# A change to a kernel

A Trainium2 kernel in Tile for eight cores. Each change is traced through the code before it is run; then its result is given, and at the end why.

## The inputs

From the reference program:

~~~python
D_MODEL = 1024
BATCH = 1
SEQ = 1024
DEPTH = 2
EXPAND = 2
D_INNER = EXPAND * D_MODEL
N_HEADS = 8
HEAD_QK = D_MODEL // N_HEADS
HEAD_V = D_INNER // N_HEADS
QK_W = N_HEADS * HEAD_QK
CONV_K = 4
CHUNK = 64
NORM_EPS = 1e-6
N_MIXERS = 2
N_GDN = (DEPTH + 1) // 2
N_MLSTM = DEPTH // 2
GDN_IN = 2 * QK_W + 2 * D_INNER + 2 * N_HEADS
MLSTM_IN = 2 * QK_W + 3 * D_INNER + 2 * N_HEADS
kernel_name = 'hybrid_gdn_mlstm_interleaved'
_drawn_inputs = setup_float32
def setup_float32(seed: int = 0) -> dict:
    key = jax.random.key(0)
    ks = jax.random.split(key, 16)
    nrm = jax.random.normal
    x = nrm(ks[0], (BATCH, SEQ, D_MODEL), jnp.float32)
    norm_w = 1.0 + 0.02 * nrm(ks[1], (DEPTH, D_MODEL), jnp.float32)
    final_norm_w = 1.0 + 0.02 * nrm(ks[2], (D_MODEL,), jnp.float32)
    gdn_w_in = nrm(ks[3], (N_GDN, D_MODEL, GDN_IN), jnp.float32) * D_MODEL ** -0.5
    gdn_conv_w = nrm(ks[4], (N_GDN, CONV_K, 2 * QK_W + D_INNER), jnp.float32) * CONV_K ** -0.5
    gdn_a_log = jnp.log(jax.random.uniform(ks[5], (N_GDN, N_HEADS), jnp.float32, 1.0, 16.0))
    dt = jnp.exp(jax.random.uniform(ks[6], (N_GDN, N_HEADS), jnp.float32, jnp.log(1e-3), jnp.log(1e-1)))
    gdn_dt_bias = dt + jnp.log(-jnp.expm1(-dt))
    gdn_norm_w = 1.0 + 0.02 * nrm(ks[7], (N_GDN, HEAD_V), jnp.float32)
    gdn_w_out = nrm(ks[8], (N_GDN, D_INNER, D_MODEL), jnp.float32) * D_INNER ** -0.5
    mlstm_w_in = nrm(ks[9], (N_MLSTM, D_MODEL, MLSTM_IN), jnp.float32) * D_MODEL ** -0.5
    mlstm_conv_w = nrm(ks[10], (N_MLSTM, CONV_K, 2 * QK_W), jnp.float32) * CONV_K ** -0.5
    mlstm_i_bias = 0.1 * nrm(ks[11], (N_MLSTM, N_HEADS), jnp.float32)
    mlstm_f_bias = jnp.linspace(3.0, 6.0, N_HEADS, dtype=jnp.float32)[None, :] + 0.1 * nrm(ks[12], (N_MLSTM, N_HEADS), jnp.float32)
    mlstm_norm_w = 1.0 + 0.02 * nrm(ks[13], (N_MLSTM, HEAD_V), jnp.float32)
    mlstm_w_out = nrm(ks[14], (N_MLSTM, D_INNER, D_MODEL), jnp.float32) * D_INNER ** -0.5
    return {'x': x, 'norm_w': norm_w, 'final_norm_w': final_norm_w,
            'gdn_w_in': gdn_w_in, 'gdn_conv_w': gdn_conv_w, 'gdn_a_log': gdn_a_log, 'gdn_dt_bias': gdn_dt_bias,
            'gdn_norm_w': gdn_norm_w, 'gdn_w_out': gdn_w_out,
            'mlstm_w_in': mlstm_w_in, 'mlstm_conv_w': mlstm_conv_w, 'mlstm_i_bias': mlstm_i_bias,
            'mlstm_f_bias': mlstm_f_bias, 'mlstm_norm_w': mlstm_norm_w, 'mlstm_w_out': mlstm_w_out}
def setup_float32(seed=0):
    import zlib
    import numpy as np
    out = dict(_drawn_inputs(seed))
    spreads = {}
    factors = {'final_norm_w': 7.719, 'gdn_norm_w': 5.015, 'mlstm_i_bias': 64.0, 'mlstm_norm_w': 33.368}
    for name, (base, spread) in spreads.items():
        noise = np.random.default_rng([zlib.crc32(name.encode()), seed]).standard_normal(out[name].shape)
        drawn = base * np.exp(spread * noise) if base else spread * noise
        out[name] = __import__('jax').numpy.asarray(drawn.astype(out[name].dtype))
    for name, factor in factors.items():
        out[name] = (out[name] * factor).astype(out[name].dtype)
    return out
def setup_inputs():
    return {k: jnp.asarray(v).astype(jnp.bfloat16) for k, v in setup_float32(0).items()}
~~~

## The kernel

This version passes the check below.

~~~python
from concourse import mybir
import concourse.bass as bass
import numpy as np
import ml_dtypes
BF = mybir.dt.bfloat16
F32 = mybir.dt.float32
I32 = mybir.dt.int32
ACT = mybir.ActivationFunctionType
OP = mybir.AluOpType
LV = [1, 2, 4, 8, 16, 32, 64]
EPS = 1e-6
QS = 128.0 ** -0.5
LN2 = 0.6931471805599453
def input_shard_spec():
    return {}
def _consts():
    ident = np.eye(128, dtype=np.float32)
    masks = np.zeros((128, 7, 64), np.float32)
    i = np.arange(128)
    for l, b in enumerate(LV):
        c = np.arange(64)
        masks[:, l, :] = ((i[:, None] // (2 * b)) == (c[None, :] // b)) & (((i[:, None] // b) % 2) == 1)
    cb = np.concatenate([ident, masks.reshape(128, 448)], 1).astype(ml_dtypes.bfloat16)
    U = np.triu(np.ones((128, 128), np.float32))
    PS = (i[:, None] % 64 == i[None, :] % 64).astype(np.float32)
    cf = np.concatenate([ident, U, PS], 1).astype(np.float32)
    return cb, cf
def kernel(tc, ins, outs):
    nc = tc.nc
    G = [list(range(8))]
    V, S, P, T = nc.vector, nc.scalar, nc.gpsimd, nc.tensor
    cbn, cfn = _consts()
    cb_d = nc.inline_tensor(cbn, name="cb_d")
    cf_d = nc.inline_tensor(cfn, name="cf_d")
    pid = nc.sync.partition_id()
    with tc.sbuf_pool(name="k", bufs=1) as kp, tc.sbuf_pool(name="w", bufs=2) as wp, \
            tc.psum_pool(name="ps", bufs=1) as pp_:
        def pj(shape=(128, 512), dt=F32, name="pj"):
            return pp_.tile(list(shape), dt, name=name, tag="pj", bufs=2)
        def mm(shape, dt=F32, name="mm"):
            return pp_.tile(list(shape), dt, name=name, tag="mm", bufs=1)
        def iv(shape, dt=F32, name="iv"):
            return pp_.tile(list(shape), dt, name=name, tag="iv", bufs=2)
        def ob(shape, dt=F32, name="ob"):
            return pp_.tile(list(shape), dt, name=name, tag="ob", bufs=1)
        def act(out, in_, f, bias=0.0, scale=1.0, accum_out=None):
            S.activation(out=out, in_=in_, func=f, bias=bias, scale=scale, accum_out=accum_out)
        x = ins["x"]
        xt = [kp.tile([128, 1024], BF, name=f"xt{c}", tag="xt", bufs=4) for c in range(8)]
        w1d = ins["gdn_w_in"][0].rearrange("(k p) n -> p k n", p=128)
        w2d = ins["mlstm_w_in"][0].rearrange("(k p) n -> p k n", p=128)
        w1qkv = kp.tile([128, 8, 512], BF, name="w1qkv")
        w1z = kp.tile([128, 8, 256], BF, name="w1z")
        w1g = kp.tile([128, 8, 2], BF, name="w1g")
        w2z = kp.tile([128, 8, 258], BF, name="w2z")
        w2qk = kp.tile([128, 8, 256], BF, name="w2qk")
        wo1 = [kp.tile([128, 4, 1024], BF, name=f"wo1{i}", tag="wo", bufs=4) for i in range(4)]
        cb = kp.tile([128, 576], BF, name="cb")
        cf = kp.tile([128, 384], F32, name="cf")
        rowsA = kp.tile([20, 128], BF, name="rowsA")
        rowsB = kp.tile([24, 128], BF, name="rowsB")
        grow = kp.tile([1, 4], BF, name="grow")
        frow = kp.tile([128, 512], BF, name="frow")
        xr = [kp.tile([128, 512], BF, name=f"xr{h}") for h in range(2)]
        D = nc.sync.dma_start
        S.dma_start(out=cb[:], in_=cb_d[:, :])
        for c in range(4):
            D(out=xt[c][:], in_=x[0, c * 128:(c + 1) * 128, :])
        P.dma_start(out=rowsA[0:16, :], in_=ins["norm_w"].rearrange("l (k p) -> (l k) p", p=128))
        P.dma_start(out=rowsA[16:18, :], in_=ins["gdn_norm_w"][0].rearrange("(k p) -> k p", p=128))
        P.dma_start(out=rowsA[18:20, :], in_=ins["mlstm_norm_w"][0].rearrange("(k p) -> k p", p=128))
        cw1 = ins["gdn_conv_w"][0]
        cw2 = ins["mlstm_conv_w"][0]
        for n, key in enumerate(("gdn_a_log", "gdn_dt_bias", "mlstm_i_bias", "mlstm_f_bias")):
            D(out=grow[:, n:n + 1], in_=ins[key][0:1, bass.ds(pid, 1)])
        D(out=w1qkv[:, :, 128:256], in_=w1d[:, :, bass.ds(pid * 128 + 1024, 128)])
        with nc.allow_non_contiguous_dma(reason="gate columns"):
            D(out=w1g[:, :, 0:1], in_=w1d[:, :, bass.ds(pid + 6144, 1)], allow_slow_non_contiguous=True)
            D(out=w1g[:, :, 1:2], in_=w1d[:, :, bass.ds(pid + 6152, 1)], allow_slow_non_contiguous=True)
        D(out=cf[:], in_=cf_d[:, :])
        D(out=rowsB[0:8, :], in_=cw1[:, 0:2048].rearrange("t (m c) -> m t c", m=2)[:, :, bass.ds(pid * 128, 128)])
        D(out=rowsB[8:16, :], in_=cw1[:, bass.ds(pid * 256 + 2048, 256)].rearrange("t (m c) -> m t c", m=2))
        D(out=w1qkv[:, :, 0:128], in_=w1d[:, :, bass.ds(pid * 128, 128)])
        D(out=rowsB[16:24, :], in_=cw2[:, 0:2048].rearrange("t (m c) -> m t c", m=2)[:, :, bass.ds(pid * 128, 128)])
        D(out=w1qkv[:, :, 256:512], in_=w1d[:, :, bass.ds(pid * 256 + 2048, 256)])
        D(out=w1z[:], in_=w1d[:, :, bass.ds(pid * 256 + 4096, 256)])
        for c in range(4, 8):
            D(out=xt[c][:], in_=x[0, c * 128:(c + 1) * 128, :])
        for h in range(2):
            for ch in range(2):
                D(out=xr[h][64 * ch:64 * ch + 64, :],
                  in_=x[0, :, ch * 512:(ch + 1) * 512][bass.ds(pid * 64 + h * 512, 64), :])
        wod1 = ins["gdn_w_out"][0].rearrange("(k p) n -> p k n", p=128)
        wod2 = ins["mlstm_w_out"][0].rearrange("(k p) n -> p k n", p=128)
        for kk in range(4):
            D(out=wo1[kk][:], in_=wod1[:, 4 * kk:4 * kk + 4, :])
        D(out=w2qk[:, :, 0:128], in_=w2d[:, :, bass.ds(pid * 128, 128)])
        D(out=w2qk[:, :, 128:256], in_=w2d[:, :, bass.ds(pid * 128 + 1024, 128)])
        D(out=w2z[:, :, 0:256], in_=w2d[:, :, bass.ds(pid * 256 + 6144, 256)])
        with nc.allow_non_contiguous_dma(reason="gate columns"):
            D(out=w2z[:, :, 256:257], in_=w2d[:, :, bass.ds(pid + 8192, 1)], allow_slow_non_contiguous=True)
            D(out=w2z[:, :, 257:258], in_=w2d[:, :, bass.ds(pid + 8200, 1)], allow_slow_non_contiguous=True)
        fw = ins["final_norm_w"]
        for ch in range(2):
            D(out=frow[64 * ch:64 * ch + 64, :],
              in_=fw[ch * 512:(ch + 1) * 512].partition_broadcast(64))
        ident = cb[:, 0:128]
        masks = cb[:, 128:576]
        identf = cf[:, 0:128]
        U = cf[:, 128:256]
        PS = cf[:, 256:384]
        ones = kp.tile([128, 1], BF, name="ones")
        onesf = kp.tile([128, 128], F32, name="onesf")
        lnc = kp.tile([128, 1], F32, name="lnc")
        V.memset(ones[:], 1.0)
        V.memset(onesf[:], 1.0)
        V.memset(lnc[:], float(np.log(0.25 * QS)))
        Xb = []
        for l in range(7):
            t = kp.tile([128, 512], BF, name=f"Xb{l}")
            P.tensor_copy(out=t[:].rearrange("p (c i) -> p c i", c=4), in_=ident.unsqueeze(1).broadcast_to([128, 4, 128]))
            Xb.append(t)
        Sg = kp.tile([128, 5, 256], BF, name="Sg")
        P.memset(Sg[:, 0, :], 0.0)
        Sm = kp.tile([128, 3, 257], BF, name="Sm")
        P.memset(Sm[:, 0, :], 0.0)
        vaug = [kp.tile([128, 4, 257], BF, name=f"vaug{h}") for h in range(2)]
        for h in range(2):
            P.memset(vaug[h][:, :, 256:257], 1.0)
        mcar = kp.tile([1, 1], F32, name="mcar")
        V.memset(mcar[:], 0.0)
        uid = [0]
        def sm(n, dt=F32):
            uid[0] += 1
            return kp.tile([128, n], dt, name=f"sm{uid[0]}")
        def tt(out, a, b, op, e=None):
            (e or V).tensor_tensor(out=out, in0=a, in1=b, op=op)
        def ts(out, a, s1, s2, o0, o1, e=None):
            (e or V).tensor_scalar(out=out, in0=a, scalar1=s1, scalar2=s2, op0=o0, op1=o1)
        def stt(out, a, s, b, o0, o1, accum_out=None):
            V.scalar_tensor_tensor(out=out, in0=a, scalar=s, in1=b, op0=o0, op1=o1, accum_out=accum_out)
        def rsqrt(xin, n, steps=2):
            ti, y, a = sm(n, I32), sm(n), sm(n)
            V.tensor_scalar(out=ti[:], in0=xin.bitcast(I32), scalar1=1, scalar2=None,
                            op0=OP.logical_shift_right)
            V.tensor_scalar(out=y[:].bitcast(I32), in0=ti[:], scalar1=-1, scalar2=1597463007,
                            op0=OP.mult, op1=OP.add)
            for _ in range(steps):
                stt(a[:], y[:], -0.5, y[:], OP.mult, OP.mult)
                tt(a[:], a[:], xin, OP.mult)
                stt(y[:], a[:], 1.5, y[:], OP.add, OP.mult)
            return y[:]
        def log1pexp_negabs(y, n):
            ab, u, l, e, p = sm(n), sm(n), sm(n), sm(n), sm(n)
            stt(ab[:], y, -1.0, y, OP.mult, OP.min)
            act(u[:], ab[:], ACT.Exp)
            ts(l[:], u[:], LN2 - 1.0, 1.0, OP.mult, OP.add)
            tt(l[:], l[:], u[:], OP.mult)
            for _ in range(2):
                act(e[:], l[:], ACT.Exp, scale=-1.0)
                stt(p[:], u[:], 1.0, e[:], OP.add, OP.mult)
                stt(l[:], l[:], -1.0, p[:], OP.add, OP.add)
            return l[:]
        colsA = kp.tile([128, 20], F32, name="colsA")
        colsB = kp.tile([128, 24], F32, name="colsB")
        prA = mm([128, 20], BF)
        T.transpose(prA[:], rowsA[:], ident[0:20, 0:20])
        V.tensor_copy(out=colsA[:], in_=prA[:])
        onesrow = kp.tile([1, 128], BF, name="onesrow")
        V.memset(onesrow[:], 1.0)
        hn = kp.tile([128, 4], F32, name="hn")
        V.tensor_scalar(out=hn[:, 0:2], in0=colsA[:, 16:18], scalar1=0.5, scalar2=None, op0=OP.mult)
        V.tensor_scalar(out=hn[:, 2:4], in0=colsA[:, 18:20], scalar1=0.25, scalar2=None, op0=OP.mult)
        dg = kp.tile([128, 24, 128], BF, name="dg")
        def gate_consts():
            pg = mm([128, 4])
            T.matmul(pg[:], onesrow[:], grow[:], start=True, stop=True)
            V.tensor_copy(out=gb[:], in_=pg[:])
            act(nea[:], gb[:, 0:1], ACT.Exp)
            V.tensor_scalar(out=nea[:], in0=nea[:], scalar1=-1.0, scalar2=None, op0=OP.mult)
        def conv_consts():
            prB = mm([128, 24], BF)
            T.transpose(prB[:], rowsB[:], ident[0:24, 0:24])
            V.tensor_copy(out=colsB[:], in_=prB[:])
            for n in list(range(4, 8)) + list(range(0, 4)) + list(range(8, 24)):
                P.tensor_scalar(out=dg[:, n, :], in0=ident, scalar1=colsB[:, n:n + 1], scalar2=0.0, op0=OP.mult, op1=OP.add)
        gb = kp.tile([128, 4], F32, name="gb")
        nea = kp.tile([128, 1], F32, name="nea")
        W2 = {}
        def load2():
            w2vo = kp.tile([128, 8, 512], BF, name="w2vo")
            W2["vo"] = w2vo
            D(out=w2vo[:, :, 0:256], in_=w2d[:, :, bass.ds(pid * 256 + 2048, 256)])
            D(out=w2vo[:, :, 256:512], in_=w2d[:, :, bass.ds(pid * 256 + 4096, 256)])
        def load_wo2():
            wo2 = [kp.tile([128, 4, 1024], BF, name=f"wo2{i}", tag="wo", bufs=4) for i in range(4)]
            W2["wo"] = wo2
            for kk in range(4):
                D(out=wo2[kk][:], in_=wod2[:, 4 * kk:4 * kk + 4, :])
        hT1 = kp.tile([128, 8, 1024], BF, name="hT1")
        rbs, r4s, rhs_ = [], [], []
        def x_stage(hf):
            ssq = sm(4)
            for c in range(4):
                h = wp.tile([128, 1024], BF, name="hx", tag=("sqk", "vT")[c % 2], bufs=1)
                if c % 2:
                    stt(h[:], xt[4 * hf + c][:], 1.0, xt[4 * hf + c][:], OP.mult, OP.mult, accum_out=ssq[:, c:c + 1])
                else:
                    act(h[:], xt[4 * hf + c][:], ACT.Square, accum_out=ssq[:, c:c + 1])
            for k2 in range(4):
                ph = pj([128, 2, 512], BF)
                for k1 in range(2):
                    k = 2 * k2 + k1
                    for c in range(4):
                        T.transpose(ph[:, k1, c * 128:(c + 1) * 128], xt[4 * hf + c][:, k * 128:(k + 1) * 128], ident)
                for k1 in range(2):
                    k = 2 * k2 + k1
                    o = hT1[:, k, hf * 512:(hf + 1) * 512]
                    if k1 == 0:
                        act(o, ph[:, k1, :], ACT.Copy, scale=colsA[:, k:k + 1])
                    else:
                        V.tensor_scalar(out=o, in0=ph[:, k1, :], scalar1=colsA[:, k:k + 1], scalar2=None, op0=OP.mult)
            v = sm(4)
            ts(v[:], ssq[:], 1.0 / 1024, EPS, OP.mult, OP.add)
            r4 = rsqrt(v[:], 4)
            r4s.append(r4)
            rh = sm(4)
            V.tensor_scalar(out=rh[:], in0=r4, scalar1=0.5, scalar2=None, op0=OP.mult)
            rhs_.append(rh)
        def rstd_rows(hf):
            r4 = r4s[hf]
            pr = mm([128, 4, 128])
            for c in range(4):
                T.matmul(pr[:, c, :], r4[:, c:c + 1].to_broadcast([128, 128]), identf, start=True, stop=True)
            rb = wp.tile([128, 512], F32, name="rb", tag="rb", bufs=1)
            S.copy(out=rb[:], in_=pr[:].rearrange("p c i -> p (c i)"))
            rbs.append(rb)
        def conv_silu(pre, m, dgi, hf, out):
            pc = pj()
            for t in range(4):
                T.matmul(pc[:], dg[:, dgi * 4 + t, :], pre[:, m, t:t + 512],
                         start=(t == 0), stop=(t == 3))
            th = wp.tile([128, 512], BF, name="th", tag="th")
            act(th[:], pc[:], ACT.Tanh, scale=0.5)
            stt(out, th[:], 1.0, pc[:], OP.add, OP.mult)
        pres = [kp.tile([128, n, 515], BF, name=f"pre{i}", tag="pre", bufs=2) for i, n in ((0, 4), (1, 4))]
        def mk_pre(i):
            if i >= 2:
                pres.append(kp.tile([128, 2, 515], BF, name=f"pre{i}", tag="pre", bufs=2))
            if i % 2 == 0:
                P.memset(pres[i][:, :, 0:3], 0.0)
            else:
                V.tensor_copy(out=pres[i][:, :, 0:3], in_=pres[i - 1][:, :, 512:515])
            return pres[i]
        hT2 = [kp.tile([128, 8, 8, 64], BF, name=f"hT2{h}") for h in range(2)]
        snd = [kp.tile([128, 8, 2, 64], BF, name=f"snd{h}", tag="snd", bufs=2) for h in range(4)]
        rcv = [kp.tile([128, 8, 2, 64], BF, name=f"rcv{h}") for h in range(2)] * 2
        h2T = [kp.tile([128, 512], BF, name=f"h2T{h}", tag="h2T", bufs=2) for h in range(2)]
        on = [kp.tile([128, 512], BF, name=f"on{h}", tag="h2T", bufs=2) for h in range(2)]
        og = [hT1[:, 4 * h:4 * h + 4, :].rearrange("p a (b f) -> p (a b) f", b=2) for h in range(2)]
        x1 = [kp.tile([128, 512], F32, name=f"x1{h}") for h in range(2)]
        def gdn(hf, cc):
            hs = slice(hf * 512, hf * 512 + 512)
            qk = wp.tile([128, 2, 512], BF, name="qk", tag="qk")
            vT = wp.tile([128, 2, 512], BF, name="vT", tag="vT", bufs=1)
            def proj1(m):
                pp = pj()
                for k in range(8):
                    T.matmul(pp[:], w1qkv[:, k, m * 128:(m + 1) * 128], hT1[:, k, hs], start=(k == 0), stop=(k == 7))
                tt(pre1[:, m, 3:515], pp[:], rbs[hf][:], OP.mult)
            zs = wp.tile([128, 4, 256], BF, name="zs", tag="zs")
            gt = sm(8)
            gtv = gt[:].rearrange("p (c g) -> p c g", g=2)
            pgt = mm([128, 8])
            for c in range(4):
                for k in range(8):
                    T.matmul(pgt[:, 2 * c:2 * c + 2], hT1[:, k, hf * 512 + c * 128:hf * 512 + (c + 1) * 128], w1g[:, k, :],
                             start=(k == 0), stop=(k == 7))
            tt(gtv, pgt[:].rearrange("p (c g) -> p c g", g=2), r4s[hf].unsqueeze(2).broadcast_to([128, 4, 2]), OP.mult)
            if hf == 0:
                gate_consts()
            rstd_rows(hf)
            if hf == 0:
                conv_consts()
            def zproj():
                for c in range(4):
                    pz = pj([128, 256])
                    for k in range(8):
                        T.matmul(pz[:], hT1[:, k, hf * 512 + c * 128:hf * 512 + (c + 1) * 128], w1z[:, k, :],
                                 start=(k == 0), stop=(k == 7))
                    th = wp.tile([128, 256], BF, name="thz", tag="thz", bufs=1)
                    act(th[:], pz[:], ACT.Tanh, scale=rhs_[hf][:, c:c + 1])
                    stt(zs[:, c, :], th[:], 1.0, pz[:], OP.add, OP.mult)
            pre1 = mk_pre(hf)
            proj1(1)
            proj1(0)
            y, g, beta = sm(4), sm(4), sm(4)
            V.tensor_scalar(out=y[:], in0=gtv[:, :, 0], scalar1=gb[:, 1:2], scalar2=None, op0=OP.add)
            l = log1pexp_negabs(y[:], 4)
            stt(g[:], y[:], 0.0, l, OP.max, OP.add)
            V.tensor_scalar(out=g[:], in0=g[:], scalar1=nea[:], scalar2=None, op0=OP.mult)
            act(beta[:], gtv[:, :, 1], ACT.Tanh, scale=0.5)
            ts(beta[:], beta[:], 0.5, 0.5, OP.mult, OP.add)
            pgc = mm([128, 8])
            T.matmul(pgc[:, 0:4], U, g[:], start=True, stop=True)
            T.matmul(pgc[:, 4:8], onesf[:], g[:], start=True, stop=True)
            gc = sm(8)
            V.tensor_copy(out=gc[:], in_=pgc[:])
            gtot = gc[:, 4:8]
            ngc, egc, egt, ekd = sm(4), sm(4), sm(4), sm(4)
            V.tensor_scalar(out=ngc[:], in0=gc[:, 0:4], scalar1=-1.0, scalar2=None, op0=OP.mult)
            act(egc[:], gc[:, 0:4], ACT.Exp)
            act(egt[:], gtot, ACT.Exp)
            tt(ekd[:], gtot, gc[:, 0:4], OP.subtract)
            act(ekd[:], ekd[:], ACT.Exp)
            prb = mm([128, 4, 128])
            for c in range(4):
                T.matmul(prb[:, c, :], g[:, c:c + 1].to_broadcast([128, 128]), U, start=True, stop=True)
            egb = wp.tile([128, 512], BF, name="egb", tag="egb", bufs=1)
            act(egb[:], prb[:].rearrange("p c i -> p (c i)"), ACT.Exp)
            E = wp.tile([128, 4, 128], BF, name="E", tag="E", bufs=1)
            dif = wp.tile([128, 4, 128], F32, name="dif", tag="dif", bufs=1)
            for c in range(4):
                V.tensor_scalar(out=dif[:, c, :], in0=prb[:, c, :], scalar1=ngc[:, c:c + 1], scalar2=0.0,
                                op0=OP.add, op1=OP.min)
            act(E[:], dif[:], ACT.Exp)
            P.affine_select(out=E[:], in_=E[:], pattern=[[0, 4], [1, 128]], compare_op=OP.is_ge, fill=0.0,
                            base=0, channel_multiplier=-1)
            for m in (1, 0):
                conv_silu(pre1, m, m, hf, qk[:, m, :])
            sq = wp.tile([128, 2, 512], BF, name="sqk", tag="sqk", bufs=1)
            act(sq[:], qk[:], ACT.Square)
            pq = mm([128, 8])
            for m in range(2):
                for c in range(4):
                    T.matmul(pq[:, m * 4 + c:m * 4 + c + 1], sq[:, m, c * 128:(c + 1) * 128], ones[:], start=True, stop=True)
            v8 = sm(8)
            ts(v8[:], pq[:], 0.25, EPS, OP.mult, OP.add)
            r8 = rsqrt(v8[:], 8)
            rq, rk = sm(4), sm(4)
            V.tensor_scalar(out=rq[:], in0=r8[:, 0:4], scalar1=0.5 * QS, scalar2=None, op0=OP.mult)
            V.tensor_scalar(out=rk[:], in0=r8[:, 4:8], scalar1=0.5, scalar2=None, op0=OP.mult)
            Dc, hb, kbc, kdc = sm(4), sm(4), sm(4), sm(4)
            tt(Dc[:], beta[:], rk[:], OP.mult)
            V.tensor_scalar(out=hb[:], in0=beta[:], scalar1=0.5, scalar2=None, op0=OP.mult)
            tt(kbc[:], Dc[:], egc[:], OP.mult)
            tt(kdc[:], rk[:], ekd[:], OP.mult)
            dm = wp.tile([128, 7, 4, 64], BF, name="dm", tag="dm", bufs=1)
            mk = masks.rearrange("p (l c) -> p l c", l=7)
            for c in range(4):
                P.tensor_scalar(out=dm[:, :, c, :], in0=mk, scalar1=Dc[:, c:c + 1], scalar2=-1.0, op0=OP.mult, op1=OP.mult)
            qg = wp.tile([128, 512], BF, name="qg", tag="qg")
            tt(qg[:], qk[:, 0, :], egb[:], OP.mult)
            AB = wp.tile([128, 4, 2, 128], BF, name="AB", tag="AB")
            for c2 in range(2):
                pk = mm([128, 2, 2, 128])
                for c1 in range(2):
                    c = 2 * c2 + c1
                    T.matmul(pk[:, c1, :, :], qk[:, 1, c * 128:(c + 1) * 128], qk[:, :, c * 128:(c + 1) * 128], start=True, stop=True)
                for c1 in range(2):
                    c = 2 * c2 + c1
                    stt(AB[:, c, :, :], pk[:, c1, :, :], rk[:, c:c + 1],
                        E[:, c, :].unsqueeze(1).broadcast_to([128, 2, 128]), OP.mult, OP.mult)
            yield
            Tm = wp.tile([128, 4, 128], BF, name="Tm", tag="Tm", bufs=1)
            Vm = wp.tile([128, 4, 128], BF, name="Vm", tag="Vm")
            idb = ident.unsqueeze(1).broadcast_to([128, 4, 128])
            P.tensor_copy(out=Tm[:], in_=idb)
            P.tensor_copy(out=Vm[:], in_=idb)
            pA = iv([128, 2, 4, 64], name="pA")
            pB = iv([128, 4, 64], name="pB")
            for l, b in enumerate(LV):
                yield
                ev = lambda t: t.rearrange("p c (n two b) -> p c two n b", two=2, b=b)
                fl = lambda t: t.rearrange("p c i -> p (c i)").rearrange("p (m two b) -> p two m b", two=2, b=b)
                ml = lambda t: t.rearrange("p c (n b) -> p (c n) b", b=b)
                for c in range(4):
                    T.matmul(pA[:, 0, c, :], AB[:, c, 1, :], ev(Tm[:])[:, c, 0], start=True, stop=True)
                xe = Xb[l][:].rearrange("p (m two b) -> p two m b", two=2, b=b)
                tt(xe[:, 0], ml(pA[:, 0]), ml(dm[:, l, :, :]), OP.mult)
                if b != 64:
                    xc = Xb[l][:].rearrange("p (c n two b) -> p c two n b", c=4, two=2, b=b)
                    T.matmul(pB[:], ident, fl(Tm[:])[:, 0], start=True, stop=False, skip_group_check=True)
                    for c in range(4):
                        T.matmul(pB[:, c, :], Vm[:, c, :], xc[:, c, 0], start=False, stop=(c == 3), skip_group_check=True)
                for c in range(4):
                    T.matmul(pA[:, 1, c, :], Xb[l][:, c * 128:(c + 1) * 128], ev(Vm[:])[:, c, 1], start=True, stop=True)
                if b != 64:
                    S.copy(out=fl(Tm[:])[:, 0], in_=ml(pB[:]))
                S.copy(out=fl(Vm[:])[:, 1], in_=ml(pA[:, 1]))
            yield
            for m in (2, 3):
                proj1(m)
            for m in (2, 3):
                conv_silu(pre1, m, m, hf, vT[:, m - 2, :])
            vk = wp.tile([128, 4, 384], BF, name="vk", tag="vk")
            vb, kb = vk[:, :, 0:256], vk[:, :, 256:384]
            kd = wp.tile([128, 4, 128], BF, name="kd", tag="kd")
            for c2 in range(2):
                pt = mm([128, 2, 3, 128], BF)
                for c1 in range(2):
                    c = 2 * c2 + c1
                    cs = slice(c * 128, (c + 1) * 128)
                    T.transpose(pt[:, c1, 0, :], qk[:, 1, cs], ident)
                    T.transpose(pt[:, c1, 1, :], vT[:, 0, cs], ident)
                    T.transpose(pt[:, c1, 2, :], vT[:, 1, cs], ident)
                for c1 in range(2):
                    c = 2 * c2 + c1
                    act(kb[:, c, :], pt[:, c1, 0, :], ACT.Copy, scale=kbc[:, c:c + 1])
                    V.tensor_scalar(out=kd[:, c, :], in0=pt[:, c1, 0, :], scalar1=kdc[:, c:c + 1], scalar2=None, op0=OP.mult)
                    act(vb[:, c, :], pt[:, c1, 1:3, :].rearrange("p a b -> p (a b)"), ACT.Copy, scale=hb[:, c:c + 1])
            uw = wp.tile([128, 4, 384], BF, name="uw", tag="uw", bufs=1)
            MT = wp.tile([128, 4, 128], BF, name="MT", tag="MT", bufs=1)
            for c in range(4):
                pu = iv([128, 384])
                T.matmul(pu[:], Vm[:, c, :], vk[:, c, :], start=True, stop=True)
                S.copy(out=uw[:, c, :], in_=pu[:])
            pM = iv([128, 4, 128])
            for c in range(4):
                T.matmul(pM[:, c, :], uw[:, c, 256:384], kd[:, c, :], start=True, stop=True)
            for c in range(4):
                stt(MT[:, c, :], ident, egt[:, c:c + 1], pM[:, c, :], OP.mult, OP.subtract)
            pw = iv([128, 4, 128])
            for c in range(4):
                T.matmul(pw[:, c, :], kb[:, c, :], Vm[:, c, :], start=True, stop=True)
            nwk = wp.tile([128, 4, 128], BF, name="nwk", tag="nwk")
            S.mul(out=nwk[:], in_=pw[:], mul=-1.0)
            zproj()
            yield
            ossq = sm(4)
            oz = wp.tile([128, 4, 256], BF, name="oz", tag="oz", bufs=1)
            for c in range(4):
                gci = 4 * hf + c
                pS = pp_.tile([128, 256], F32, name="pS", tag="ch")
                T.matmul(pS[:], kd[:, c, :], uw[:, c, 0:256], start=True, stop=False)
                T.matmul(pS[:], MT[:, c, :], Sg[:, gci % 5, :], start=False, stop=True)
                V.tensor_copy(out=Sg[:, (gci + 1) % 5, :], in_=pS[:])
            for c in range(4):
                yield
                gci = 4 * hf + c
                pw2 = iv([128, 256], name="pw2")
                T.matmul(pw2[:], Vm[:, c, :], vb[:, c, :], start=True, stop=False)
                T.matmul(pw2[:], nwk[:, c, :], Sg[:, gci % 5, :], start=False, stop=True)
                w = wp.tile([128, 256], BF, name="w", tag="w")
                S.copy(out=w[:], in_=pw2[:])
                po = pp_.tile([128, 256], F32, name="po", tag="o")
                T.matmul(po[:], qg[:, c * 128:(c + 1) * 128], Sg[:, gci % 5, :], start=True, stop=False)
                T.matmul(po[:], AB[:, c, 0, :], w[:], start=False, stop=True)
                js = wp.tile([128, 256], BF, name="js", tag="js", bufs=1)
                act(js[:], po[:], ACT.Square, accum_out=ossq[:, c:c + 1])
                tt(oz[:, c, :], po[:], zs[:, c, :], OP.mult)
            yield
            v4, s2 = sm(4), sm(4)
            tt(s2[:], rq[:], rq[:], OP.mult)
            stt(v4[:], ossq[:], 1.0 / 256, s2[:], OP.mult, OP.mult)
            V.tensor_scalar(out=v4[:], in0=v4[:], scalar1=EPS, scalar2=None, op0=OP.add)
            r4 = rsqrt(v4[:], 4)
            sc = sm(4)
            tt(sc[:], r4, rq[:], OP.mult)
            tt(sc[:], sc[:], r4s[hf], OP.mult)
            send_out(oz, sc, hn[:, 0:2], hf)
            yield
        def send_out(oz, sc, ncol, xi):
            for c in range(4):
                V.tensor_scalar(out=oz[:, c, :], in0=oz[:, c, :], scalar1=sc[:, c:c + 1], scalar2=None, op0=OP.mult)
            pt = ob([128, 2, 4, 128], BF)
            for c in range(4):
                for e in range(2):
                    T.transpose(pt[:, e, c, :], oz[:, c, e * 128:(e + 1) * 128], ident)
            for e in range(2):
                src = pt[:, e, :, :].rearrange("p c t -> p (c t)").rearrange("p (s t) -> p s t", t=64)
                if e == 0:
                    act(snd[xi][:, :, e, :], src, ACT.Copy, scale=ncol[:, 0:1])
                else:
                    V.tensor_scalar(out=snd[xi][:, :, e, :], in0=src, scalar1=ncol[:, 1:2], scalar2=None, op0=OP.mult)
            n = cc.remote_dma_broadcast_einops(rcv[xi][:].rearrange("p r e t -> p r (e t)"),
                                               snd[xi][:].rearrange("p r e t -> p r (e t)"),
                                               remote_sem=cc.sems[xi], rearrange="R p S f -> S p R f")
            cc.wait_inc(cc.sems[xi], n, acquire=[rcv[xi][:]])
        def outproj(hf, wo, xi, resid, cc):
            py = ob([128, 512])
            for k in range(16):
                for ch in range(2):
                    last = T.matmul(py[64 * ch:64 * ch + 64, :], rcv[xi][:, k // 2, k % 2, :],
                             wo[k // 4][:, k % 4, ch * 512:(ch + 1) * 512],
                             start=(k == 0), stop=(k == 15), tile_position=(0, 64 * ch), skip_group_check=True)
            xo = x1[hf]
            tt(xo[:], py[:], resid, OP.add)
            ss = sm(1)
            js = wp.tile([128, 512], BF, name="js2", tag="h2", bufs=1)
            act(js[:], xo[:], ACT.Square, accum_out=ss[:])
            pp = ob([128, 1])
            T.matmul(pp[:], PS, ss[:], start=True, stop=True)
            v = sm(1)
            ts(v[:], pp[:], 1.0 / 1024, EPS, OP.mult, OP.add)
            return xo, rsqrt(v[:], 1), last
        def gather_h(hf, xo, r, cc):
            h2 = wp.tile([128, 512], BF, name="h2", tag="h2", bufs=1)
            V.tensor_scalar(out=h2[:], in0=xo[:], scalar1=r, scalar2=None, op0=OP.mult)
            pt = ob([128, 4, 2, 64], BF)
            for j in range(4):
                T.transpose(pt[:, j, :, :].rearrange("p a b -> p (a b)"), h2[:, j * 128:(j + 1) * 128], ident)
            mine = h2T[hf][:].rearrange("p (a j t) -> p a j t", a=2, j=4)
            for ch in range(2):
                tt(mine[:, ch], pt[:, :, ch, :], colsA[:, 8 + 4 * ch:12 + 4 * ch].unsqueeze(2).broadcast_to([128, 4, 64]), OP.mult)
            n = cc.remote_dma_broadcast_einops(hT2[hf][:].rearrange("p r k t -> p r (k t)"), h2T[hf][:],
                                               remote_sem=cc.sems[4 + hf], repeat="R p f -> S p R f")
            cc.wait_inc(cc.sems[4 + hf], n, acquire=[hT2[hf][:]])
        def mlstm(hf, cc):
            hT = hT2[hf]
            qk = wp.tile([128, 2, 512], BF, name="qk", tag="qk")
            va = vaug[hf]
            gate = wp.tile([128, 4, 256], BF, name="gate", tag="zs")
            gt = sm(8)
            gtv = gt[:].rearrange("p (c g) -> p c g", g=2)
            for c in range(4):
                pz = pj([128, 258])
                for k in range(8):
                    for e in range(2):
                        T.matmul(pz[64 * e:64 * e + 64, :], hT[:, 2 * c + e, k, :], w2z[:, k, :], start=(k == 0),
                                 stop=(k == 7), tile_position=(0, 64 * e), skip_group_check=True)
                th = wp.tile([128, 256], BF, name="thz", tag="thz", bufs=1)
                act(th[:], pz[:, 0:256], ACT.Tanh, scale=0.5)
                V.tensor_copy(out=gtv[:, c, :], in_=pz[:, 256:258])
                stt(gate[:, c, :], th[:], 1.0, pz[:, 0:256], OP.add, OP.mult)
            yield
            ip, y, lf = sm(4), sm(4), sm(4)
            V.tensor_scalar(out=ip[:], in0=gtv[:, :, 0], scalar1=gb[:, 2:3], scalar2=None, op0=OP.add)
            V.tensor_scalar(out=y[:], in0=gtv[:, :, 1], scalar1=gb[:, 3:4], scalar2=None, op0=OP.add)
            l = log1pexp_negabs(y[:], 4)
            stt(lf[:], y[:], 0.0, l, OP.min, OP.subtract)
            pb = mm([128, 4])
            T.matmul(pb[:], U, lf[:], start=True, stop=False)
            pfx = sm(5)
            if hf == 0:
                V.memset(pfx[:, 0:1], 0.0)
            else:
                V.tensor_copy(out=pfx[:, 0:1], in_=lfc[0][:, 4:5])
            V.tensor_copy(out=pfx[:, 1:5], in_=lf[:])
            for c in range(1, 5):
                tt(pfx[:, c:c + 1], pfx[:, c:c + 1], pfx[:, c - 1:c], OP.add)
            lfc.append(pfx)
            T.matmul(pb[:], onesf[:], pfx[:, 0:4], start=False, stop=True)
            B, a, alnc = sm(4), sm(4), sm(4)
            V.tensor_copy(out=B[:], in_=pb[:])
            tt(a[:], ip[:], B[:], OP.subtract)
            V.tensor_scalar(out=alnc[:], in0=a[:], scalar1=lnc[:], scalar2=None, op0=OP.add)
            pa = mm([4, 128])
            T.matmul(pa[:], a[:], identf, start=True, stop=True)
            rm = wp.tile([4, 128], F32, name="rm", tag="rm", bufs=1)
            ar = wp.tile([4, 128], F32, name="ar", tag="ar", bufs=1)
            V.tensor_copy(out=ar[:], in_=pa[:])
            V.tensor_tensor_scan(out=rm[:], data0=ar[:], data1=ar[:], initial=-3e38, op0=OP.max, op1=OP.max)
            pe = mm([1, 4])
            T.matmul(pe[:], rm[:, 127:128], identf[0:4, 0:4], start=True, stop=True)
            me = kp.tile([1, 5], F32, name=f"me{hf}")
            V.tensor_copy(out=me[:, 0:1], in_=mcar[:])
            V.tensor_copy(out=me[:, 1:5], in_=pe[:])
            for c in range(1, 5):
                tt(me[:, c:c + 1], me[:, c:c + 1], me[:, c - 1:c], OP.max)
            V.tensor_copy(out=mcar[:], in_=me[:, 4:5])
            pmb = mm([128, 12])
            T.matmul(pmb[:, 0:5], onesf[0:1, :], me[:], start=True, stop=True)
            T.matmul(pmb[:, 8:12], rm[:], identf[0:4, 0:4], start=True, stop=True)
            mb = sm(12)
            V.tensor_copy(out=mb[:, 0:5], in_=pmb[:, 0:5])
            V.tensor_copy(out=mb[:, 8:12], in_=pmb[:, 8:12])
            mprev, mend = mb[:, 0:4], mb[:, 1:5]
            wst, wkey, emt, t4 = sm(4), sm(4), sm(4), sm(4)
            tt(t4[:], mprev, mend, OP.subtract)
            act(wst[:], t4[:], ACT.Exp)
            tt(wkey[:], alnc[:], mend, OP.subtract)
            act(wkey[:], wkey[:], ACT.Exp)
            tt(emt[:], mb[:, 8:12], mprev, OP.max)
            tt(emt[:], emt[:], B[:], OP.add)
            act(emt[:], emt[:], ACT.Exp, scale=-1.0)
            prb = mm([128, 4, 128])
            for c in range(4):
                T.matmul(prb[:, c, :], identf[0:4, c:c + 1].to_broadcast([4, 128]), rm[:], start=True, stop=True)
            Mb = wp.tile([128, 4, 128], F32, name="dif", tag="dif", bufs=1)
            for c in range(4):
                V.tensor_scalar(out=Mb[:, c, :], in0=prb[:, c, :], scalar1=mprev[:, c:c + 1], scalar2=None, op0=OP.max)
            Pm = wp.tile([128, 4, 128], BF, name="E", tag="E", bufs=1)
            inter = wp.tile([128, 4, 128], BF, name="egb", tag="egb", bufs=1)
            for c in range(4):
                act(Pm[:, c, :], Mb[:, c, :], ACT.Exp, scale=-1.0, bias=alnc[:, c:c + 1])
                act(inter[:, c, :], Mb[:, c, :], ACT.Exp, scale=-1.0, bias=mprev[:, c:c + 1])
            P.affine_select(out=Pm[:], in_=Pm[:], pattern=[[0, 4], [1, 128]], compare_op=OP.is_ge, fill=0.0,
                            base=0, channel_multiplier=-1)
            yield
            pre2 = mk_pre(2 + hf)
            for m in range(2):
                pp = pj()
                for k in range(8):
                    T.matmul(pp[:], w2qk[:, k, m * 128:(m + 1) * 128], hT[:, :, k, :], start=(k == 0), stop=(k == 7))
                if m % 2:
                    V.tensor_copy(out=pre2[:, m, 3:515], in_=pp[:])
                else:
                    S.copy(out=pre2[:, m, 3:515], in_=pp[:])
            for m in range(2):
                conv_silu(pre2, m, 4 + m, hf, qk[:, m, :])
            for c in range(4):
                yield
                pv = pj()
                for k in range(8):
                    for e in range(2):
                        T.matmul(pv[64 * e:64 * e + 64, :], hT[:, 2 * c + e, k, :], W2["vo"][:, k, :], start=(k == 0),
                                 stop=(k == 7), tile_position=(0, 64 * e), skip_group_check=True)
                th = wp.tile([128, 256], BF, name="thz", tag="thz", bufs=1)
                act(th[:], pv[:, 256:512], ACT.Tanh, scale=0.5)
                V.tensor_copy(out=va[:, c, 0:256], in_=pv[:, 0:256])
                stt(gate[:, c, :], th[:], 1.0, gate[:, c, :], OP.add, OP.mult)
            yield
            qi = wp.tile([128, 512], BF, name="qg", tag="qg")
            tt(qi[:], qk[:, 0, :], inter[:].rearrange("p c i -> p (c i)"), OP.mult)
            pk = mm([128, 4, 128])
            for c in range(4):
                cs = slice(c * 128, (c + 1) * 128)
                T.matmul(pk[:, c, :], qk[:, 1, cs], qk[:, 0, cs], start=True, stop=True)
            AT = wp.tile([128, 4, 128], BF, name="AT", tag="nwk")
            tt(AT[:], pk[:], Pm[:], OP.mult)
            pt = mm([128, 4, 128], BF)
            for c in range(4):
                T.transpose(pt[:, c, :], qk[:, 1, c * 128:(c + 1) * 128], ident)
            kw = wp.tile([128, 4, 128], BF, name="kw", tag="MT", bufs=1)
            for c in range(4):
                if c % 2:
                    act(kw[:, c, :], pt[:, c, :], ACT.Copy, scale=wkey[:, c:c + 1])
                else:
                    V.tensor_scalar(out=kw[:, c, :], in0=pt[:, c, :], scalar1=wkey[:, c:c + 1], scalar2=None, op0=OP.mult)
            ossq, nq = sm(4), sm(4)
            oz = wp.tile([128, 4, 256], BF, name="oz", tag="oz", bufs=1)
            for c in range(4):
                gci = 4 * hf + c
                pS = pp_.tile([128, 257], F32, name="pS2", tag="ch")
                T.matmul(pS[:], kw[:, c, :], va[:, c, :], start=True, stop=True)
                stt(Sm[:, (gci + 1) % 3, :], Sm[:, gci % 3, :], wst[:, c:c + 1], pS[:], OP.mult, OP.add)
                po = pp_.tile([128, 257], F32, name="po2", tag="o")
                T.matmul(po[:], qi[:, c * 128:(c + 1) * 128], Sm[:, gci % 3, :], start=True, stop=False)
                T.matmul(po[:], AT[:, c, :], va[:, c, :], start=False, stop=True)
                js = wp.tile([128, 256], BF, name="js", tag="js", bufs=1)
                act(js[:], po[:, 0:256], ACT.Square, accum_out=ossq[:, c:c + 1])
                V.tensor_copy(out=nq[:, c:c + 1], in_=po[:, 256:257])
                tt(oz[:, c, :], po[:, 0:256], gate[:, c, :], OP.mult)
            den, v4 = sm(4), sm(4)
            stt(den[:], nq[:], -1.0, nq[:], OP.mult, OP.max)
            tt(den[:], den[:], emt[:], OP.max)
            V.tensor_scalar(out=den[:], in0=den[:], scalar1=1e18, scalar2=None, op0=OP.min)
            stt(v4[:], den[:], EPS, den[:], OP.mult, OP.mult)
            stt(v4[:], ossq[:], 1.0 / 256, v4[:], OP.mult, OP.add)
            r4 = rsqrt(v4[:], 4)
            send_out(oz, r4, hn[:, 2:4], 2 + hf)
            yield
        lfc = []
        with tc.collective(replica_groups=G, shared_outs=[t[:] for t in rcv[:2]] + [t[:] for t in hT2] + [hT1[:]],
                           sems=8) as cc:
            def adv(g, n=1):
                for _ in range(n):
                    next(g)
            def finish(hf, xo, r):
                stt(on[hf][:], xo[:], r, frow[:], OP.mult, OP.mult)
                n = cc.remote_dma_broadcast_einops(og[hf], on[hf][:], remote_sem=cc.sems[6 + hf],
                                                   repeat="R p f -> S p R f")
                cc.wait_inc(cc.sems[6 + hf], n, acquire=[og[hf]])
                for ch in range(2):
                    nc.sync.dma_start(
                        out=outs[0][0, hf * 512:(hf + 1) * 512, ch * 512:(ch + 1) * 512].rearrange("(r t) n -> t r n", t=64),
                        in_=og[hf][64 * ch:64 * ch + 64])
            x_stage(0)
            g0 = gdn(0, cc)
            adv(g0, 16)
            load2()
            x_stage(1)
            g1 = gdn(1, cc)
            adv(g1, 5)
            xo, r, last = outproj(0, wo1, 0, xr[0][:], cc)
            with tc.issue_after(last.ins):
                adv(g1, 5)
            gather_h(0, xo, r, cc)
            adv(g1, 6)
            m0 = mlstm(0, cc)
            adv(m0, 3)
            xo, r, last = outproj(1, wo1, 1, xr[1][:], cc)
            load_wo2()
            with tc.issue_after(last.ins):
                adv(m0, 4)
            gather_h(1, xo, r, cc)
            adv(m0, 1)
            m1 = mlstm(1, cc)
            adv(m1, 3)
            xo, r, last = outproj(0, W2["wo"], 2, x1[0][:], cc)
            with tc.issue_after(last.ins):
                adv(m1, 4)
            finish(0, xo, r)
            adv(m1, 1)
            xo, r, last = outproj(1, W2["wo"], 3, x1[1][:], cc)
            finish(1, xo, r)
~~~

## The check

Each version is built for the chip and then run in the instruction-level simulator with its race detector on. The run must end, and the outputs must be finite and agree with the reference within bounds. A version can fail by a data race, a semaphore race, a deadlock, NaN or inf, wrong values, a read of memory that it has not written, or a refusal by the build. The simulator fills memory that was never written with NaN and refuses most reads of bytes that still belong to an earlier tile. Tile gives a tile its slot at its first write; tiles of one tag take their slots in the order in which the code first writes them, while other ready work may be reordered; a deadlock over slots is found when the kernel is built. The race detector takes semaphore waits and drains, with what follows from them, as order. Queue order serves between TensorE's matmuls and transposes, except in the row-tile case below; on another engine it does not order a compute instruction's write after an earlier compute instruction's read, whatever the distance. It also counts as data races, when nothing orders them, two engines on one PSUM bank and 32-partition quadrant, reads included; two matmuls from different row tiles of one tiling mode into one bank and quadrant; and two Pool instructions in which different Q7 cores both read or both write the same 16 partitions, the cores being counted from each operand's start partition. A wait on an engine's compute instruction covers its earlier compute instructions. Most reads of SBUF or PSUM bytes last written under another tensor's name are refused, padding included.

## Change 1, to the kernel above

~~~diff
--- before.py
+++ after.py
@@ -652,8 +652,9 @@
             send_out(oz, r4, hn[:, 2:4], 2 + hf)
             yield
         lfc = []
-        with tc.collective(replica_groups=G, shared_outs=[t[:] for t in rcv[:2]] + [t[:] for t in hT2] + [hT1[:]],
-                           sems=8) as cc:
+        with tc.block(schedule_with_timeline_sim=True), \
+                tc.collective(replica_groups=G, shared_outs=[t[:] for t in rcv[:2]] + [t[:] for t in hT2] + [hT1[:]],
+                              sems=8) as cc:
             def adv(g, n=1):
                 for _ in range(n):
                     next(g)
@@ -674,7 +675,7 @@
             g1 = gdn(1, cc)
             adv(g1, 5)
             xo, r, last = outproj(0, wo1, 0, xr[0][:], cc)
-            with tc.issue_after(last.ins):
+            if True:
                 adv(g1, 5)
             gather_h(0, xo, r, cc)
             adv(g1, 6)
@@ -682,14 +683,14 @@
             adv(m0, 3)
             xo, r, last = outproj(1, wo1, 1, xr[1][:], cc)
             load_wo2()
-            with tc.issue_after(last.ins):
+            if True:
                 adv(m0, 4)
             gather_h(1, xo, r, cc)
             adv(m0, 1)
             m1 = mlstm(1, cc)
             adv(m1, 3)
             xo, r, last = outproj(0, W2["wo"], 2, x1[0][:], cc)
-            with tc.issue_after(last.ins):
+            if True:
                 adv(m1, 4)
             finish(0, xo, r)
             adv(m1, 1)
~~~

### Trace

1. Hunk 1 puts `tc.block(schedule_with_timeline_sim=True)` around the collective. From `x_stage(0)` to the last `finish`, everything is traced inside it. The shared buffers `rcv[:2]`, `hT2`, `hT1` and `sems=8` are unchanged. Hunk 2 turns `issue_after` around `adv(g1, 5)` into `if True:`. Hunk 3 does so for `adv(m0, 4)` and for `adv(m1, 4)`. No shape, tag, bank or index changes.

2. Hunks 2 and 3: does correctness need the removed edges? `issue_after` added NoSync edges behind `last`, the final matmul of `outproj`. Data edges remain: `outproj` writes `py` in tag `ob`, the advanced `g1` steps use `iv`, and the `m0` steps use `mm`, `pj`, `ch` and `o`. Each live PSUM tile has its own bank. The count is pj 2 + mm 1 + iv 2 + ob 1 + ch 1 + o 1 = 8 banks, unchanged. The edges only place TensorE work in the queue, so no data hazard opens.

3. Does a freer order break an accumulation group? `pgt` holds four start/stop groups in one bank, where a `start` clears the bits of the whole bank and quadrants. Finished columns keep their data. TensorE instructions on one tile keep queue order, so `start` for c=1 stays behind k=7 of c=0. `py` uses column tiles at partitions 0 and 64, which are different quadrants, with row tile 0 for both. `pB` opens with the identity matmul and then adds, on the same tile and in order. These places hold.

4. Can a peer overwrite `rcv[0]` for xi=2 while it is still read for xi=0? The xi=2 send needs `oz` of `mlstm(0)`, which needs `hT2[0]`. That waits on `sems[4]` for every core's `gather_h(0)`, whose data comes from `py` after all 16 k. So every core has read `rcv[0]`. For xi=3 the same chain runs through `sems[5]` and `outproj(1, ...)`. Neither chain used `issue_after`.

5. Can `finish(0)` land in a peer's `hT1` while `gdn(1)` reads it? The peer's xi=2 send needs its m0 `oz`, tag `oz` with bufs=1. That slot frees only after g1's `oz` is transposed, which needs `zproj`, `proj1` and the gates of g1. Every hT1 read therefore precedes it. This chain follows data and slots, so it survives a new schedule.

6. Hunk 1 again: which tile crosses the block's edge? `xt` has eight tiles with `tag="xt", bufs=4`. Before the block, `for c in range(4): D(out=xt[c][:], ...)` fills slots 0 to 3. Also before it, `for c in range(4, 8): D(out=xt[c][:], ...)` asks for four more slots.

7. Trip c=4 needs the slot of `xt[0]`. The readers of `xt[0]` are the `ACT.Square` at c=0 and the transposes of `xt[4 * hf + c]` in `x_stage(0)`. `x_stage(0)` is called only after the collective opens, now inside the new block. c=5, 6 and 7 likewise need `xt[1]`, `xt[2]` and `xt[3]`, read only in there. Before the change these loads and their releasing readers could be scheduled together, since the passing version runs.

8. Is the block a separate scheduling unit? It takes its own scheduler choice, so its contents must be ordered by a scheduler other than the outer one. An outer load that waits for a release inside, while the block comes after the outer instructions, closes a cycle: load of `xt[4]` -> release of `xt[0]` -> `x_stage(0)` in the block -> end of the outer part, which holds that load. The implementation of `tc.block` is not printed and the Trainium skill does not say how it bounds scheduling, so this step rests on that reading.

9. Do other tags cross in that manner? `wo1` has 4 tiles in 4 slots outside, and `wo2` is first written inside, which is harmless. `pre`, `snd` and `h2T` are first written inside. Tag `mm` has `prA` written and read before the block. Only `xt` has an outer first write that waits on an inner read.

10. Weighing: data, PSUM and cross-core chains hold without the removed edges. The remaining danger is the block edge cutting tag `xt`, whose fifth tile is loaded outside while its slot is freed only inside. It would be met first, while the kernel is built, as a deadlock over slots. The forecast is a deadlock; a pass remains possible if the block is only a scheduling hint.

Verdict before the run: it deadlocks (chance of passing: 33 in 100).

### Result

The version deadlocked.

~~~text
concourse.bass_interp.DeadlockException: Deadlock detected!
Tile xt4_109 (needed by I-152, InstDMACopy from kernel.py::88) is waiting for a slot of tag 'xt' of pool 'k' (bufs=4); all of that tag's slots are held by xt0_105, xt1_106, xt2_107, xt3_108.
If the tiles on a line above must be live at the same time, raise bufs= for their tag or give some of them another tag.
Core 0, ins I-153, InstDMACopy from kernel.py::88 deadlocked waiting for instruction I-152, InstDMACopy from kernel.py::88 to start in instruction I-153
Core 0, ins I-154, InstDMACopy from kernel.py::88 deadlocked waiting for instruction I-153, InstDMACopy from kernel.py::88 to start in instruction I-154
Core 0, ins I-231, BassTileConditionalBlock from kernel.py::655 deadlocked waiting for instruction I-155, InstDMACopy from kernel.py::88 to complete in instruction I-231
Core 0, ins I-231, BassTileConditionalBlock from kernel.py::655 deadlocked waiting for instruction I-152, InstDMACopy from kernel.py::88 to complete in instruction I-231
Core 0, ins I-2528, BassTilePoolBoundary (release boundary of pool ps) from kernel.py::37 deadlocked waiting for instruction I-444, InstActivation from kernel.py::47 to complete in instruction I-2528
Core 0, ins I-2528, BassTilePoolBoundary (release boundary of pool ps) from kernel.py::37 deadlocked waiting for instruction I-2206, InstTensorCopy from kernel.py::599 to complete in instruction I-2528
Core 0, ins I-2528, BassTilePoolBoundary (release boundary 
~~~

## Trying a fix

Steps 6 to 8 found it: I-152 at line 88 loads xt4_109 outside, while xt0_105 to xt3_108 are released inside block I-231, which itself waits for I-152. The repair brings the four late loads inside, after `x_stage(0)`; no second tag crosses so.

~~~diff
--- before.py
+++ after.py
@@ -85,6 +85,4 @@
         D(out=w1qkv[:, :, 256:512], in_=w1d[:, :, bass.ds(pid * 256 + 2048, 256)])
         D(out=w1z[:], in_=w1d[:, :, bass.ds(pid * 256 + 4096, 256)])
-        for c in range(4, 8):
-            D(out=xt[c][:], in_=x[0, c * 128:(c + 1) * 128, :])
         for h in range(2):
             for ch in range(2):
@@ -669,4 +667,6 @@
                         in_=og[hf][64 * ch:64 * ch + 64])
             x_stage(0)
+            for c in range(4, 8):
+                D(out=xt[c][:], in_=x[0, c * 128:(c + 1) * 128, :])
             g0 = gdn(0, cc)
             adv(g0, 16)
~~~

The first four `xt` tiles load outside, are released by `x_stage(0)` inside, and only then are the last four loaded, so the cycle is gone. They still precede `x_stage(1)`. Slot counts, SBUF total and the 8 PSUM banks stay the same. The remaining risk is the order chosen by the timeline scheduler without `issue_after`, which the deadlock hid; data and slot chains appear to cover the cross-core writes. Chance of passing: 80 in 100.

The patched version deadlocked.

~~~text
concourse.bass_interp.DeadlockException: Deadlock detected!
Tile xt4_109 (needed by I-299, InstDMACopy from kernel.py::670) is waiting for a slot of tag 'xt' of pool 'k' (bufs=4); all of that tag's slots are held by xt0_105, xt1_106, xt2_107, xt3_108.
Tile wo20_1817 (needed by I-1821, InstDMACopy from kernel.py::197) is waiting for a slot of tag 'wo' of pool 'k' (bufs=4); all of that tag's slots are held by wo10_118, wo11_119, wo12_120, wo13_121.
If the tiles on a line above must be live at the same time, raise bufs= for their tag or give some of them another tag.
Core 0, ins I-300, InstDMACopy from kernel.py::670 deadlocked waiting for instruction I-299, InstDMACopy from kernel.py::670 to start in instruction I-300
Core 0, ins I-301, InstDMACopy from kernel.py::670 deadlocked waiting for instruction I-300, InstDMACopy from kernel.py::670 to start in instruction I-301
[cut]
~~~

### A second try, on top of the first

The first try fell short: loading `xt4_109` at line 670 inside the block still finds xt0_105 to xt3_108 holding all four slots, although their readers in `x_stage(0)` come earlier. So the order of the loads was only half the fault. `wo20_1817` (I-1821, line 197) waits likewise for wo10_118 to wo13_121, filled outside and read by `outproj` inside. Likely a tile opened outside is released outside, after the whole block, though its last reader is inside. The output is cut after I-301, so tags such as `pre`, `snd` and `h2T`, with tile() calls outside, cannot be cleared by it. Hunk 1 set this off by where it opens `tc.block`. This repair is to keep every reused tile, its tile() call, first write and last read within one block. Opening that block right after the pools does so for all tags.

~~~diff
--- before.py
+++ after.py
@@ -35,5 +35,6 @@
     pid = nc.sync.partition_id()
     with tc.sbuf_pool(name="k", bufs=1) as kp, tc.sbuf_pool(name="w", bufs=2) as wp, \
-            tc.psum_pool(name="ps", bufs=1) as pp_:
+            tc.psum_pool(name="ps", bufs=1) as pp_, \
+            tc.block(schedule_with_timeline_sim=True):
         def pj(shape=(128, 512), dt=F32, name="pj"):
             return pp_.tile(list(shape), dt, name=name, tag="pj", bufs=2)
@@ -651,7 +652,6 @@
             yield
         lfc = []
-        with tc.block(schedule_with_timeline_sim=True), \
-                tc.collective(replica_groups=G, shared_outs=[t[:] for t in rcv[:2]] + [t[:] for t in hT2] + [hT1[:]],
-                              sems=8) as cc:
+        with tc.collective(replica_groups=G, shared_outs=[t[:] for t in rcv[:2]] + [t[:] for t in hT2] + [hT1[:]],
+                           sems=8) as cc:
             def adv(g, n=1):
                 for _ in range(n):
~~~

Loads, setup and collective now share one block with the timeline scheduler, so releases of `xt` and `wo` tiles fall in the same scope as the loads that wait for them, and no other tag crosses an edge. Pools stay outside, as in the change, and space is unchanged. The risk left is a new order without `issue_after`, which could show a race or a slot cycle that the first deadlock hid; the data and slot chains speak against it. Chance of passing: 77 in 100.

The patched version passed the check.

The run confirms that with loads, setup and collective in one block the check passes; it was not run on a chip. The patch cures the fault and gives up no part of the change, whose scheduler now also orders the setup. The loads moved to after `x_stage(0)` stayed there. The first try's "released by `x_stage(0)` inside" is false: its run still showed the first four `xt` tiles holding the slots. The second try's demand that the tile() call stand in the same block is not shown: Tile gives the slot at the first write.

## Why change 1 failed

Two things hold the slots of tag `xt`. The first message shows that the block is one unit that waits for the outer loads. The first try removed that wait, and its run shows the second: the four tiles loaded outside keep their slots even though `x_stage(0)`, their last reader, comes before the late loads and needs none of them. A last read inside a block therefore does not free, within that block, a slot taken outside by an SBUF tile that the block only reads. That the release falls after the block is the reading that fits both runs; the source of `tc.block` is not printed, and the first try's output is cut after I-301, so any line on the block itself is missing there.

The wait of tag `wo` proves less. `load_wo2` needs slots whose readers include `outproj(1, wo1, ...)`, which needs `x_stage(1)` and so the late `xt` loads; it could be a consequence. By the same rule it would still stop there.

Before change 1 no block stood between loads and readers. The passing version keeps the `if True:` lines, so the lost `issue_after` edges are not the cause.

On a chip. The build stops while the instructions are being ordered, so no program exists and nothing reaches a chip.

The trace in hindsight. The forecast of a deadlock was right. Steps 6 to 8 found the first cycle, and I-231 waiting for I-152 and I-155 bears out step 8's guess that the block is one unit. They do not give the whole rule: the first try broke that cycle and the slots stayed held.

Step 9 is too narrow. It calls `wo2`, first written inside, "harmless", but its slots are taken by `wo1` outside, the same crossing that kept tag `xt` blocked in the first try.

Step 2 is false twice. "the advanced `g1` steps use `iv`": steps 6 to 10 of `g1` also run `proj1`, `conv_silu` and `zproj` in `pj` and the transposes in `mm`. "the `m0` steps use `mm`, `pj`, `ch` and `o`": steps 4 to 7 of `m0` are the four `W2["vo"]` projections, all in `pj`; `mm`, `ch` and `o` come with the later `adv(m0, 1)`.

The patched version keeps `if True:`, which settles for the checker that those edges were not needed.

To carry over. When a scheduling block is put around part of a Tile kernel, check each tag with more tiles than bufs: a slot taken by a write before the block is not to be counted on inside it, even after its last read there. Where a later tile of the tag needs that slot, keep the earlier tile's first write and last read in one block with the later tile's first write, or let the earlier tile be written and last read before the block.
